# A change to a kernel

A Trainium2 kernel in Tile. Each change is traced through the code before it is run; then its result is given, and at the end why.

## The inputs

From the reference program:

~~~python
D_MODEL = 1024
BATCH = 1
SEQ = 2048
DEPTH = 1
DEC_BATCH = 8
DEC_SEQ = 8
PAST_LEN = 2048
PAGE_SIZE = 128
H_RET = D_MODEL // 256
DK_RET = 128
DV_RET = 128
H_SB = D_MODEL // 128
D_SB = 64
RET_W = H_RET * DV_RET
SB_W = H_SB * D_SB
MIX_W = RET_W + SB_W
IN_W = 4 * RET_W + 3 * SB_W
D_FF = ((8 * D_MODEL // 3 + 127) // 128) * 128
CONV_W = 3
BLOCK = 128
ROPE_BASE = 10000.0
EPS = 1e-6
N_ADA = 6
SB_BIAS_INIT = -8.0
kernel_name = "hymba_retention_stickbreaking_convffn_step"
_drawn_inputs = setup_inputs
def setup_inputs(seed: int = 0) -> dict:
    key = jax.random.key(seed)
    ks = jax.random.split(key, 24)
    f32 = jnp.float32
    n_pages = PAST_LEN // PAGE_SIZE
    n_used = DEC_BATCH * n_pages
    n_phys = n_used + max(1, n_used // 4)
    def nrm(k, shape, s):
        return jax.random.normal(k, shape, f32) * s
    page_table = jax.random.permutation(ks[4], n_phys)[:n_used].reshape(DEC_BATCH, n_pages).astype(jnp.int32)
    return {
        'x_prompt': nrm(ks[0], (BATCH, SEQ, D_MODEL), 1.0),
        'x_sample': nrm(ks[1], (DEC_BATCH, DEC_SEQ, D_MODEL), 1.0),
        'cache_k_pages': nrm(ks[2], (DEPTH, n_phys, PAGE_SIZE, H_SB, D_SB), 1.0),
        'cache_v_pages': nrm(ks[3], (DEPTH, n_phys, PAGE_SIZE, H_SB, D_SB), 1.0),
        'page_table': page_table,
        'state_ret': nrm(ks[5], (DEPTH, DEC_BATCH, H_RET, DK_RET, DV_RET), 0.5),
        'state_conv': nrm(ks[6], (DEPTH, DEC_BATCH, CONV_W - 1, D_FF), 1.0),
        'c_prompt': nrm(ks[7], (BATCH, D_MODEL), 1.0),
        'c_sample': nrm(ks[8], (DEC_BATCH, D_MODEL), 1.0),
        'w_ada': nrm(ks[9], (DEPTH, D_MODEL, N_ADA * D_MODEL), 0.5 * D_MODEL ** -0.5),
        'b_ada': nrm(ks[10], (DEPTH, N_ADA * D_MODEL), 0.02),
        'norm_mix': 1.0 + nrm(ks[11], (DEPTH, D_MODEL), 0.02),
        'w_in': nrm(ks[12], (DEPTH, D_MODEL, IN_W), D_MODEL ** -0.5),
        'ret_gn': 1.0 + nrm(ks[13], (DEPTH, RET_W), 0.02),
        'sb_gn': 1.0 + nrm(ks[14], (DEPTH, SB_W), 0.02),
        'sb_bias': SB_BIAS_INIT + nrm(ks[23], (DEPTH, H_SB), 0.1),
        'w_out': nrm(ks[15], (DEPTH, MIX_W, D_MODEL), MIX_W ** -0.5),
        'norm_ffn': 1.0 + nrm(ks[16], (DEPTH, D_MODEL), 0.02),
        'w_up_gate': nrm(ks[17], (DEPTH, D_MODEL, D_FF), D_MODEL ** -0.5),
        'w_up_val': nrm(ks[18], (DEPTH, D_MODEL, D_FF), D_MODEL ** -0.5),
        'conv_w': nrm(ks[19], (DEPTH, CONV_W, D_FF), CONV_W ** -0.5),
        'conv_b': nrm(ks[20], (DEPTH, D_FF), 0.02),
        'w_down': nrm(ks[21], (DEPTH, D_FF, D_MODEL), D_FF ** -0.5),
        'norm_final': 1.0 + nrm(ks[22], (D_MODEL,), 0.02),
    }
def setup_inputs(seed=0):
    import zlib
    import numpy as np
    out = dict(_drawn_inputs(seed))
    spreads = {}
    factors = {'ret_gn': 8.0,
     'sb_gn': 8.0,
     'sb_bias': 7.2,
     'norm_ffn': 2.92,
     'conv_b': 8.0,
     'norm_final': 2.819}
    for name, (base, spread) in spreads.items():
        noise = np.random.default_rng([zlib.crc32(name.encode()), seed]).standard_normal(out[name].shape)
        drawn = base * np.exp(spread * noise) if base else spread * noise
        out[name] = __import__('jax').numpy.asarray(drawn.astype(out[name].dtype))
    for name, factor in factors.items():
        out[name] = (out[name] * factor).astype(out[name].dtype)
    return out
~~~

## The kernel

This version passes the check below. Parts that the changes do not touch are left out, as marked.

~~~python
import numpy as np
import concourse.bass as bass
from concourse import mybir
F32 = mybir.dt.float32
F32R = mybir.dt.float32r
I32 = mybir.dt.int32
AF = mybir.ActivationFunctionType
ALU = mybir.AluOpType
PSUM = bass.MemoryType.PSUM
DRAM = bass.MemoryType.DRAM
P = 128
D = 1024
KT = D // P
SEQ = 2048
NB = 4
TB = SEQ // NB
NT = TB // P
DB = 8
DS = 8
NS = DB * DS
# ... lines 21 to 24 left out
DFF = 2816
FT = DFF // P
# ... lines 27 to 36 left out
    half = 64
# ... lines 38 to 41 left out
    rot = np.stack(
        [np.concatenate([cos, cos], 0), np.concatenate([-sin, sin], 0)]
    ).astype(f4)
# ... lines 45 to 55 left out
    ident = np.eye(P)
# ... lines 57 to 60 left out
    same = (tok[:, None] // DS) == (tok[None, :] // DS)
# ... lines 62 to 95 left out
        ident=ident, selb=selb, bo2=bo2, sel4=sel4, fold=fold, selp=selp, sels=sels,
# ... lines 97 to 109 left out
class _Stream:
    def __init__(self, gen, total):
        self.gen, self.total, self.got, self.live = gen, float(total), 0.0, True
    def step(self):
        try:
            got = next(self.gen)
        except StopIteration:
            self.live = False
            return True
        if got is None:
            return False
        self.got += got
        return True
def _weave(streams, until=None):
    while any(s.live for s in streams) and (until is None or until.live):
        for s in sorted((s for s in streams if s.live), key=lambda s: s.got / s.total):
            if s.step():
                break
        else:
            raise RuntimeError("streams wait for each other")
def body(tc, I, O):
# ... lines 131 to 133 left out
    done = set()
    def T(pl, shape, dt, tag):
        count[0] += 1
        return pl.tile(shape, dt, tag=tag, name=f"{tag}_{count[0]}")
    def tt(eng, o, a, b, op):
        eng.tensor_tensor(o, a, b, op)
    def f(ap):
        return ap.bitcast(F32)
    def dma(eng, o, i):
        eng.dma_start(f(o) if o.dtype == F32R else o, f(i) if i.dtype == F32R else i)
    def ld(o, i):
        dma(sp, o, i)
    def sv(o, i):
        dma(sp, o, i)
    def split(hi, lo, src):
        act.copy(hi, src)
        tt(dve, lo, src, f(hi), ALU.subtract)
    w_in, w_out = I["w_in"][0], I["w_out"][0]
    w_ug, w_uv, w_dn = I["w_up_gate"][0], I["w_up_val"][0], I["w_down"][0]
    xp = I["x_prompt"][0]
# ... lines 154 to 156 left out
    dram_cm = tc.tile_pool(name="dram", bufs=1, space=DRAM)
    dram = dram_cm.__enter__()
# ... lines 159 to 164 left out
    rq_sc = [T(dram, [HR, P, TB], F32, f"rq{g}") for g in range(NB)]
    rk_sc = [T(dram, [HR, P, TB], F32, f"rk{g}") for g in range(NB)]
    rv_sc = [T(dram, [NT, P, 512], F32, f"rv{g}") for g in range(NB)]
    rg_sc = [T(dram, [NT, P, 512], F32, f"rg{g}") for g in range(NB)]
    rqs_sc = T(dram, [HR, P, NS], F32, "rqs")
    rks_sc = T(dram, [HR, P, NS], F32, "rks")
    rvs_sc = T(dram, [NS, 512], F32, "rvs")
    rgs_sc = T(dram, [NS, 512], F32, "rgs")
    mix_sc = [
# ... lines 174 to 179 stand in the diff
    cp = cp_cm.__enter__()
    con = T(cp, [P, C_SMALL], F32, "con")
    ld(con, I["con"][:, 0:C_SMALL])
    def cc(n, p=P):
        o, w = WHERE[n]
        return con[:p, o : o + w]
    def load_c(pl, n, p=P):
        o, w = WHERE[n]
        t = T(pl, [p, w], F32, "c_" + n)
        ld(t, I["con"][:p, o : o + w])
        return t
    ident = cc("ident")
# ... lines 192 to 195 left out
    coef = [T(cp, [P, KT, 9], F32, f"coef{i}") for i in range(4)]
    bb = T(cp, [P, HS], F32, "bb")
    ld(bb, I["sb_bias"][0].partition_broadcast(P))
    nb = T(cp, [P, HS], F32, "nb")
    dve.tensor_scalar(nb, bb, -1.0, None, ALU.mult)
    vecs = T(cp, [P, 108], F32, "vecs")
    gnm = T(cp, [P, 512], F32, "gnm")
    ld(gnm, I["ret_gn"][0].partition_broadcast(P))
    carry = T(cp, [P, FT, 2], F32, "carry")
# ... lines 205 to 211 stand in the diff
    whl_cm = tc.tile_pool(name="whl", bufs=6)
    wraw, whl, small = wraw_cm.__enter__(), whl_cm.__enter__(), sm_cm.__enter__()
    def psum_pools(nd, nz, na):
        cms = [
            tc.tile_pool(name="psd", bufs=nd, space=PSUM, reuse_waits="tile"),
            tc.tile_pool(name="psz", bufs=nz, space=PSUM, reuse_waits="tile"),
        ]
        if na:
            cms.append(tc.tile_pool(name="psa", bufs=na, space=PSUM))
        return cms, [c.__enter__() for c in cms]
    ps_cms, (psd, psz, psa) = psum_pools(4, 3, 1)
    def pd():
        return T(psd, [P, 512], F32, "d")
    def pz():
        return T(psz, [P, 512], F32, "z")
    def w_split(src, a, b):
        hi = T(whl, [P, a * b], F32R, "whl").rearrange("p (a b) -> p a b", a=a)
        lo = T(whl, [P, a * b], F32R, "whl").rearrange("p (a b) -> p a b", a=a)
        split(hi, lo, src)
        return hi, lo
    def w_fm(src, c0):
        raw = T(wraw, [P, 2048], F32, "raw").rearrange("p (a b) -> p a b", a=8)
        ld(raw, src[:, c0 : c0 + 256].rearrange("(k p) c -> p k c", p=P))
        for m in range(2):
            yield w_split(raw[:, :, m * P : (m + 1) * P], 8, P)
    def w_rows(src, r0, n, c0, pl=None):
# ... lines 238 to 245 left out
    def w_tm(src, r0, n, c0):
        for r, raw in w_rows(src, r0, n, c0):
            for q in range(0, raw.shape[1], 2):
                yield r + q, w_split(raw[:, q : q + 2], 2, 512)
    def mm3(ps, s, m, start, stop):
        (sh, sl), (mh, ml) = s, m
        pe.matmul(ps, sh, mh, start=start, stop=False)
        pe.matmul(ps, sh, ml, start=False, stop=False)
# ... lines 254 to 310 stand in the diff
        act.activation(sq, o, AF.Square)
        yield
        pm = pz()
        for t in range(nt):
            pe.matmul(pm[:w, 2 * t : 2 * t + 2], sq[:, t * w : (t + 1) * w], cc("bo2"), start=True, stop=True)
        ms = T(small, [P, 32], F32, "sbms")
        dve.tensor_copy(ms[:w, : 2 * nt], pm[:w, : 2 * nt])
        r = rstd_of(ms[:w, : 2 * nt], 2 * nt, 1.0 / DH, w)
        r4 = T(small, [P, 4, 4], F32, "sbr4")
        rh = T(small, [P, 32], F32R, "sbrh")
        rv = r[:w, : 2 * nt].rearrange("p (t a) -> p t a", a=2)
        rhv = rh[:w, : 2 * nt].rearrange("p (t a) -> p t a", a=2)
        pool.tensor_copy(rhv, rv)
        pool.tensor_copy(r4[:w, :nt, 0:2], f(rhv))
        tt(pool, r4[:w, :nt, 2:4], rv, f(rhv), ALU.subtract)
        yield
        pt = pz()
        for t in range(nt):
            pe.transpose(pt[:4, t * w : (t + 1) * w], r4[:w, t, :], ident[:w, :w])
        rt = T(pl, [P, n], F32R, "sbsq")[:4]
        act.copy(rt, pt[:4, :n])
# ... lines 332 to 339 stand in the diff
            ("conv_b", V_CB, 22), ("sb_gn", V_SG, 4),
        ):
            src = I[nme][0]
            if nme == "conv_w":
                src = src.rearrange("j (a p) -> (j a) p", p=P)
            else:
                src = src.rearrange("(a p) -> a p", p=P)
            ld(rows[o : o + n, :], src)
        ps = pz()
        pe.transpose(ps[:, :108], rows, ident[:108, :108])
        dve.tensor_copy(vecs, ps[:, :108])
        c9 = T(pl, [P, D], F32, "hx")[:9]
        ld(c9[0:1, :], I["c_prompt"])
        ld(c9[1:9, :], I["c_sample"])
        sg = T(pl, [P, D], F32, "hj")[:9]
        act.activation(sg, c9, AF.Sigmoid)
        tt(dve, c9, c9, sg, ALU.mult)
# ... lines 357 to 364 stand in the diff
        return s9, s18
    def state_rows(pl):
        ps = pz()
        for half in range(2):
            r = T(pl, [P, 2048], F32, "raw")[:16, : DFF // 2]
            ld(r, I["state_conv"][0].rearrange("b j d -> (b j) d")[:, half * (DFF // 2) : (half + 1) * (DFF // 2)])
            for q in range(FT // 2):
                i = half * (FT // 2) + q
                pe.transpose(ps[:, i * 16 : (i + 1) * 16], r[:, q * P : (q + 1) * P], ident[:16, :16])
# ... lines 374 to 376 left out
    def ada(pl, s9, s18, js, whole):
        for j in js:
            ar = T(pl, [P, 512], F32, "ar")[:19]
# ... lines 380 to 386 left out
            else:
                for k0, raw in w_rows(I["w_ada"][0], 0, KT, j * 512):
                    ps = pz()
                    for q in range(0, 4, 2):
                        wt = w_split(raw[:, q : q + 2], 2, 512)
# ... lines 392 to 412 left out
            else:
# ... lines 414 to 420 left out
                ks = slice(half * 4, half * 4 + 4)
# ... lines 422 to 431 left out
    def raw_features(hp):
        xT = T(hp, [P, KT, TB + NS], F32, "xT")
        for i, o, n in TILES + [(NT, TB, NS)]:
# ... lines 435 to 437 left out
            for kh in range(2):
# ... lines 439 to 443 left out
                src = ps[:, : 4 * n].rearrange("p (k t) -> p k t", k=4)
                (act.copy if kh else dve.tensor_copy)(xT[:, kh * 4 : kh * 4 + 4, o : o + n], src)
        return xT
    def modulate(xT, A, B, acts):
        for k in range(KT):
            x = xT[:, k, :]
            dve.tensor_scalar(x[:, :TB], x[:, :TB], A[:, k, 0:1], B[:, k, 0:1], ALU.mult, ALU.add)
            v = x[:, TB:].rearrange("p (b t) -> p b t", b=DB)
# ... lines 452 to 462 stand in the diff
        ld(rt[:, :, :TB], I["rot"][:, :, g * TB : (g + 1) * TB].rearrange("c p t -> p c t"))
        if samp:
# ... lines 465 to 474 stand in the diff
            if samp:
                sv(dst_s.rearrange("c p t -> p c t"), st[:, :, TB:])
        def sb_qk():
            for j2 in range(2):
                for col, sc, ss, isk in ((SQ, q_sc, qs_sc, False), (SK, k_sc, ks_sc, True)):
                    for m, wt in enumerate(w_fm(w_in, col + j2 * 256)):
                        j = 2 * j2 + m
                        st = T(ip, [P, 2, t], F32R, "st")
                        kf = T(ip, [P, t], F32, "kf") if isk else None
# ... lines 484 to 547 left out
        def ret_qk():
            for j2 in range(2):
                for col, sc, ss in ((RQ, rq_sc, rqs_sc), (RK, rk_sc, rks_sc)):
                    for m, wt in enumerate(w_fm(w_in, col + j2 * 256)):
                        h = 2 * j2 + m
                        o = T(ip, [P, t], F32, "kf")
                        for ps, c0, c1 in dense_fm(wt, acts, t):
                            n = c1 - c0
                            sw = T(ip, [P, 512], F32, "hf")
                            act.copy(sw[0:64, :n], ps[64:128, :n])
                            act.copy(sw[64:128, :n], ps[0:64, :n])
                            tt(dve, o[:, c0:c1], ps[:, :n], rt[:, 0, c0:c1], ALU.mult)
                            tt(pool, sw[:, :n], sw[:, :n], rt[:, 1, c0:c1], ALU.mult)
                            tt(dve, o[:, c0:c1], o[:, c0:c1], sw[:, :n], ALU.add)
                        sv(sc[g][h], o[:, :TB])
# ... lines 563 to 583 stand in the diff
            yield from retn()
            yield from stick()
        else:
            yield from stick()
            yield from retn()
    def decode(dp):
        hmask = load_c(dp, "hmask")
        pt32 = T(dp, [1, DB * NPG], I32, "ptab")
# ... lines 592 to 594 left out
        ps = pz()
        pe.matmul(ps[:, 0:1], cc("selb", HS), sbc, start=True, stop=True)
        bias = T(dp, [P, 2], F32, "dbias")
# ... lines 598 to 609 left out
        oT = T(dp, [P, 4, NS], F32, "oT")
# ... lines 611 to 723 left out
        ks = [(pr, sg, bi) for pr in range(DB // 2) for sg in range(7, -1, -1) for bi in range(2)]
# ... lines 725 to 733 left out
        for t in range(len(ks) + 4):
# ... lines 735 to 745 left out
            for _ in range(3):
                if nv < len(vs) and vs[nv][0] < ready:
                    v_step()
                    nv += 1
                    yield 0.45
        while nv < len(vs) + 2:
            v_step()
# ... lines 753 to 761 stand in the diff
        done.add("decode")
    def group_norm(ps, gg, qd, pl, n):
        mv = T(pl, [P, HR, 2], F32, "mv")
        for h in range(HR):
            st = T(pl, [P, 6], F32, "bst")
            dve.bn_stats(st[:n], ps[:n, h * P : (h + 1) * P])
            dve.bn_aggr(mv[:n, h, :], st[:n])
        va = T(pl, [P, HR], F32, "va")
# ... lines 770 to 776 left out
        on = T(pl, [P, 512], F32, "on")
        for h in range(HR):
            act.activation(
                on[:n, h * P : (h + 1) * P], ps[:n, h * P : (h + 1) * P], AF.Identity,
                bias=nm[:n, h : h + 1], scale=r[:n, h : h + 1],
# ... lines 782 to 793 left out
        st = {}
# ... lines 795 to 913 left out
    def attention(blocks, tp):
# ... lines 915 to 957 left out
        def turn(u, kt):
# ... lines 959 to 963 left out
            cs = slice(i0 * P, 512)
# ... lines 965 to 967 left out
        def av(u, kt):
            g, j, a, s = units[u]
            cs = slice(kt * P if s == g else 0, 512)
            if s == g and kt == 0:
                accs[0] = T(psa, [P, 512], F32, "acc")
            for c, m in enumerate(hl.pop((u, kt))):
                pe.matmul(
                    accs[0][:, cs], kv[u][1][:, kt, :], m[:, cs],
                    start=(s == g and kt == 0 and c == 0), stop=(s == 0 and kt == NT - 1 and c == 1),
                )
            if s == 0 and kt == NT - 1:
                if a == 0:
                    o2s[0] = T(tp, [P, 512], F32, "o2")
                lo = T(tp, [P, 512], F32, "sbsq")[:64]
                act.copy(lo, accs[0][64:128, :])
                tt(dve, o2s[0][a * DH : (a + 1) * DH, :], accs[0][0:64, :], lo, ALU.add)
# ... lines 984 to 991 stand in the diff
                sv(mix_sc[g][4 + j][:, c, :], mh[c])
            if j == 3:
                done.add(("attn", g))
        total = 4 * len(units)
        t = 0
        while t < total + 6 or posts:
            if 5 <= t < total + 5:
# ... lines 999 to 1001 left out
            if t < total:
                while ("in", units[t // 4][0]) not in done:
                    yield None
                qk(*divmod(t, 4))
            if posts:
                try:
                    next(posts[0])
                except StopIteration:
# ... lines 1010 to 1100 stand in the diff
                    for ps, c0, c1 in dense_fm(wt, acts, t):
                        tt(dve, u[:, c0:c1], ps[:, : c1 - c0], u[:, c0:c1], ALU.mult)
                    fx = T(fp, [P, 2 * t], F32R, "ff").rearrange("p (c t) -> p c t", c=2)
# ... lines 1104 to 1156 stand in the diff
            acts = [T(ap, [P, 4, 2, TB + NS], F32R, "act") for _ in range(2)]
            modulate(xT, coef[0], coef[1], acts)
            state_rows(hp)
        ins = _Stream(
            chain(in_block(0, acts, ap, ip, True), *[in_block(g, None, ap, ip, False) for g in range(1, NB)]), 650.0
        )
        with tile_pool("dec", 2) as dp0:
            dp = _Bufs(
                dp0,
                dict(page=3, khl=2, vhl=2, aT=12, qsm=1, ksm=1, c_hmask=1, oT=1,
# ... lines 1167 to 1200 stand in the diff
class _Bufs:
    def __init__(self, pool, bufs):
        self.pool, self.bufs = pool, bufs
    def tile(self, shape, dt, tag, name):
        if tag in self.bufs:
            return self.pool.tile(shape, dt, tag=tag, name=name, bufs=self.bufs[tag])
        return self.pool.tile(shape, dt, tag=tag, name=name)
_INS = [
# ... lines 1209 to 1224 left out
def kernel(**inputs):
# ... lines 1226 to 1229 left out
    arrays, ins, outs = {}, {}, {}
# ... lines 1231 to 1233 left out
    for key, a in arrays.items():
        ins[key[3:]] = nc.dram_tensor(key, a.shape, mybir.dt.from_np(a.dtype), kind="ExternalInput").ap()
    for name, shape, _ in _OUTS:
        outs[name] = nc.dram_tensor(f"out_{name}", shape, F32, kind="ExternalOutput").ap()
# ... lines 1238 to 1241 left out
~~~

## The check

Each version is built for the chip and then run in the instruction-level simulator with its race detector on. The run must end, and the outputs must be finite and agree with the reference within bounds. A version can fail by a data race, a semaphore race, a deadlock, NaN or inf, wrong values, a read of memory that it has not written, or a refusal by the build. The simulator fills memory that was never written with NaN and refuses most reads of bytes that still belong to an earlier tile. Tile gives a tile its slot at its first write; tiles of one tag take their slots in the order in which the code first writes them, while other ready work may be reordered; a deadlock over slots is found when the kernel is built.

## Change 1, to the kernel above

~~~diff
--- before.py
+++ after.py
@@ -174,6 +174,7 @@
         [T(dram, [P, 2, TB], F32, f"mx{g}{k}") for k in range(KT)] for g in range(NB)
     ]
     mixs_sc = [T(dram, [P, 2, NS], F32, f"ms{k}") for k in range(KT)]
+    h_sc = [[T(dram, [P, 2, TB], F32, f"h{g}{k}") for k in range(KT)] for g in range(1, NB)]
     gp_sc = [T(dram, [P, D], F32, f"gp{i}") for i in range(2)]
     gs_sc = [T(dram, [NS, D], F32, f"gs{i}") for i in range(2)]
     cp_cm = tc.tile_pool(name="con", bufs=1)
@@ -205,7 +206,6 @@
     pool.memset(carry, 0.0)
     scarry = T(cp, [P, FT, DB, 2], F32, "scarry")
     TILES = [(i, i * P, P) for i in range(NT)]
-    ahead = {}
     V_NM, V_NF, V_CW, V_CB, V_SG = 0, 8, 16, 82, 104
     sm_cm = tc.tile_pool(name="small", bufs=3)
     wraw_cm = tc.tile_pool(name="wraw", bufs=2)
@@ -254,57 +254,83 @@
         pe.matmul(ps, sl, mh, start=False, stop=stop)
     def chunks(t):
         return [(0, 512)] if t == 512 else [(0, 288), (288, 576)]
+    def fm_banks(t):
+        return [(pd() if c0 == 0 else pz(), c0, c1) for c0, c1 in chunks(t)]
+    def fm_chunk(wt, acts, ps, c0, c1):
+        for k in range(KT):
+            a = acts[k // 4][:, k % 4]
+            mm3(ps, (wt[0][:, k, :], wt[1][:, k, :]), (a[:, 0, c0:c1], a[:, 1, c0:c1]), k == 0, k == KT - 1)
     def dense_fm(wt, acts, t):
-        hi, lo = wt
-        out = []
-        for c0, c1 in chunks(t):
-            out.append((pd(), c0, c1))
+        out = fm_banks(t)
         for k in range(KT):
+            a = acts[k // 4][:, k % 4]
             for ps, c0, c1 in out:
                 mm3(
-                    ps[:, : c1 - c0],
-                    (hi[:, k, :], lo[:, k, :]),
-                    (acts[k // 4][:, k % 4, 0, c0:c1], acts[k // 4][:, k % 4, 1, c0:c1]),
-                    k == 0,
-                    k == KT - 1,
+                    ps[:, : c1 - c0], (wt[0][:, k, :], wt[1][:, k, :]), (a[:, 0, c0:c1], a[:, 1, c0:c1]),
+                    k == 0, k == KT - 1,
                 )
         return out
+    def dense_pair(wts, acts, t):
+        outs = [fm_banks(t) for _ in wts]
+        for h in range(2):
+            for wt, out in zip(wts, outs):
+                if t == 512:
+                    fm_chunk(wt, acts, out[0][0][:, h * 256 : h * 256 + 256], h * 256, h * 256 + 256)
+                else:
+                    ps, c0, c1 = out[h]
+                    fm_chunk(wt, acts, ps[:, : c1 - c0], c0, c1)
+        return outs
     def rstd_of(ss, n, scale, p=P):
         t = T(small, [P, 32], F32, "rs_a")
         r = T(small, [P, 32], F32, "rs_b")
         pool.tensor_scalar(t[:p, :n], ss, scale, EPS, ALU.mult, ALU.add)
         tt(pool, r[:p, :n], t[:p, :n], nhalf[:p, :n], ALU.pow)
         return r
+    def row_rstd(x, junks, p=P):
+        ss = T(small, [P, 2], F32, "ss")
+        for c, junk in enumerate(junks):
+            act.activation(junk[:p, :512], x[:p, c * 512 : (c + 1) * 512], AF.Square, accum_out=ss[:p, c : c + 1])
+        return rows_rstd(ss, p)
+    def rows_rstd(ss, p=P):
+        t = T(small, [P, 1], F32, "sst")
+        tt(pool, t[:p], ss[:p, 0:1], ss[:p, 1:2], ALU.add)
+        return rstd_of(t[:p], 1, 1.0 / D, p)
     def row_norm(x, out, junk, p=P):
-        ss = T(small, [P, 1], F32, "ss")
-        act.activation(junk[:p, :], x[:p, :], AF.Square, accum_out=ss[:p])
-        r = rstd_of(ss[:p], 1, 1.0 / D, p)
+        r = row_rstd(x, [junk[:, :512], junk[:, 512:]], p)
         act.activation(out[:p, :], x[:p, :], AF.Copy, scale=r[:p, 0:1])
+    def half_features(x, o, n, kh, A, B, acts, hpool):
+        ks = slice(kh * 4, kh * 4 + 4)
+        ps = pz()
+        for k in range(4):
+            pe.transpose(
+                ps[:, k * n : (k + 1) * n], x[:n, (kh * 4 + k) * P : (kh * 4 + k + 1) * P], ident[:n, :n]
+            )
+        h = T(hpool, [P, 512], F32, "hf")
+        if n == P and kh == 0:
+            v = lambda a: a[:, : 4 * n].rearrange("p (k t) -> p k t", k=4)
+            cf = lambda a: a[:, ks, 0:1].to_broadcast([P, 4, n])
+            tt(dve, v(h), v(ps), cf(A), ALU.mult)
+            tt(dve, v(h), v(h), cf(B), ALU.add)
+        elif n == P:
+            for k in range(4):
+                c = slice(k * P, (k + 1) * P)
+                act.activation(
+                    h[:, c], ps[:, c], AF.Identity, bias=B[:, 4 + k, 0:1], scale=A[:, 4 + k, 0:1]
+                )
+        else:
+            for k in range(4):
+                v = lambda a: a[:, k * n : (k + 1) * n].rearrange("p (b t) -> p b t", b=DB)
+                cf = lambda a: a[:, kh * 4 + k, 1:9].unsqueeze(2).to_broadcast([P, DB, DS])
+                tt(dve, v(h), v(ps), cf(A), ALU.mult)
+                tt(dve, v(h), v(h), cf(B), ALU.add)
+        hi, lo = acts[:, :, 0, o : o + n], acts[:, :, 1, o : o + n]
+        src = h[:, : 4 * n].rearrange("p (k t) -> p k t", k=4)
+        act.copy(hi, src)
+        tt(dve, lo, src, f(hi), ALU.subtract)
     def to_features(x, o, n, A, B, acts, hpool):
         for kh in range(2):
-            ks = slice(kh * 4, kh * 4 + 4)
-            ps = pz()
-            for k in range(4):
-                pe.transpose(
-                    ps[:, k * n : (k + 1) * n], x[:n, (kh * 4 + k) * P : (kh * 4 + k + 1) * P], ident[:n, :n]
-                )
-            h = T(hpool, [P, 512], F32, "hf")
-            if n == P:
-                v = lambda a: a[:, : 4 * n].rearrange("p (k t) -> p k t", k=4)
-                cf = lambda a: a[:, ks, 0:1].to_broadcast([P, 4, n])
-                tt(dve, v(h), v(ps), cf(A), ALU.mult)
-                tt(dve, v(h), v(h), cf(B), ALU.add)
-            else:
-                for k in range(4):
-                    v = lambda a: a[:, k * n : (k + 1) * n].rearrange("p (b t) -> p b t", b=DB)
-                    cf = lambda a: a[:, kh * 4 + k, 1:9].unsqueeze(2).to_broadcast([P, DB, DS])
-                    tt(dve, v(h), v(ps), cf(A), ALU.mult)
-                    tt(dve, v(h), v(h), cf(B), ALU.add)
-            split(
-                acts[kh][:, :, 0, o : o + n], acts[kh][:, :, 1, o : o + n],
-                h[:, : 4 * n].rearrange("p (k t) -> p k t", k=4),
-            )
-    def sb_norm(o, n, pl, gain, out):
+            half_features(x, o, n, kh, A, B, acts[kh], hpool)
+    def sb_norm(o, n, pl, gain, tag):
         w = min(P, n)
         nt = n // w
         sq = T(pl, [P, n], F32, "sbsq")
@@ -332,8 +358,10 @@
         yield
         pb = pz()
         pe.matmul(pb[:, :n], sel4, rt, start=True, stop=True)
+        out = T(pl, [P, n], F32, tag)
         dve.scalar_tensor_tensor(out, o, gain, pb[:, :n], ALU.mult, ALU.mult)
-    def prep(pl):
+        return out
+    def prep(pl, kp):
         rows = T(pl, [108, P], F32, "vrows")
         for nme, o, n in (
             ("norm_mix", V_NM, 8), ("norm_ffn", V_NF, 8), ("conv_w", V_CW, 66),
@@ -357,8 +385,8 @@
         ps = pz()
         for k in range(KT):
             pe.transpose(ps[:, k * 16 : k * 16 + 9], c9[:, k * P : (k + 1) * P], ident[:9, :9])
-        s18 = T(cp, [P, KT, 18], F32R, "s18")
-        s9 = T(cp, [P, KT, 9], F32, "s9")
+        s18 = T(kp, [P, KT, 18], F32R, "s18")
+        s9 = T(kp, [P, KT, 9], F32, "s9")
         pv = ps[:, : KT * 16].rearrange("p (k s) -> p k s", s=16)[:, :, 0:9]
         dve.tensor_copy(s9, pv)
         split(s18[:, :, 0:9], s18[:, :, 9:18], s9)
@@ -452,11 +480,22 @@
             for c, op in ((A, ALU.mult), (B, ALU.add)):
                 tt(pool, v, v, c[:, k, 1:9].unsqueeze(2).to_broadcast([P, DB, DS]), op)
             split(acts[k // 4][:, k % 4, 0, :], acts[k // 4][:, k % 4, 1, :], x)
-    def in_rows(g, ip, i):
-        x = T(ip, [P, D], F32, "xt")
-        ld(x, xp[g * TB + i * P : g * TB + (i + 1) * P, :])
-        row_norm(x, x, T(ip, [P, D], F32, "vst"))
-        return x
+    def features(ip):
+        for g in range(1, NB):
+            for i in range(NT):
+                x = T(ip, [P, D], F32, "xt")
+                ld(x, xp[g * TB + i * P : g * TB + (i + 1) * P, :])
+                r = row_rstd(x, [T(ip, [P, 512], F32, "hf") for _ in range(2)])
+                act.activation(x, x, AF.Copy, scale=r[:, 0:1])
+                hs = [T(ip, [P, 4, 2, P], F32R, "vst") for _ in range(1)]
+                for kh in range(2):
+                    if kh:
+                        hs.append(T(ip, [P, 4, 2, P], F32R, "vst"))
+                    half_features(x, 0, P, kh, coef[0], coef[1], hs[kh], ip)
+                    for k in range(4):
+                        sv(h_sc[g - 1][kh * 4 + k][:, :, i * P : (i + 1) * P], hs[kh][:, k])
+                    yield 0.5
+            done.add(("feat", g))
     def in_block(g, acts, ap, ip, samp):
         t = TB + (NS if samp else 0)
         rt = T(ip, [P, 2, t], F32, "rot")
@@ -465,10 +504,11 @@
             ld(rt[:, :, TB:], I["rot"][:, :, SEQ:].rearrange("c p t -> p c t"))
         tiles = TILES + ([(NT, TB, NS)] if samp else [])
         if acts is None:
+            while ("feat", g) not in done:
+                yield None
             acts = [T(ap, [P, 4, 2, t], F32R, "act") for _ in range(2)]
-            for i, o, n in tiles:
-                to_features(ahead.pop((g, i), None) or in_rows(g, ip, i), o, n, coef[0], coef[1], acts, ip)
-                yield 1.0
+            for k in range(KT):
+                ld(acts[k // 4][:, k % 4], h_sc[g - 1][k])
         cost = 10.4 * t / 512
         def put(dst, dst_s, st):
             sv(dst.rearrange("c p t -> p c t"), st[:, :, :TB])
@@ -563,21 +603,13 @@
                         if samp:
                             sv(ss[h], o[:, TB:])
                         yield cost / 2
-        def look_ahead():
-            if g + 1 < NB:
-                for i in range(2):
-                    ahead[(g + 1, i)] = in_rows(g + 1, ip, i)
         def stick():
             yield from sb_qk()
-            if g == NB - 1:
-                look_ahead()
             yield from token_major(SV, fin_v)
             done.add(("in", g))
         def retn():
             yield from ret_qk()
             yield from token_major(RV, fin_rv)
-            if g < NB - 1:
-                look_ahead()
             yield from token_major(RG, fin_rg)
             done.add(("ret", g))
         if g == NB - 1:
@@ -753,9 +785,7 @@
             nv += 1
             yield 0.45
         for j in range(4):
-            m = T(dp, [P, NS], F32, "dm")
-            for _ in sb_norm(oT[:, j, :], NS, dp, vecs[:, V_SG + j : V_SG + j + 1], m):
-                yield 0.2
+            m = yield from steps(sb_norm(oT[:, j, :], NS, dp, vecs[:, V_SG + j : V_SG + j + 1], "dm"), 0.2)
             mh = T(dp, [P, 2, NS], F32R, "dmh")
             split(mh[:, 0], mh[:, 1], m)
             sv(mixs_sc[4 + j], mh)
@@ -984,8 +1014,7 @@
                 if a == 1:
                     posts.append(post(g, j, o2s[0]))
         def post(g, j, o2):
-            m = T(tp, [P, 512], F32, "sbm")
-            yield from sb_norm(o2, 512, tp, vecs[:, V_SG + j : V_SG + j + 1], m)
+            m = yield from sb_norm(o2, 512, tp, vecs[:, V_SG + j : V_SG + j + 1], "sbsq")
             mh = [T(tp, [P, 512], F32R, "ahl") for _ in range(2)]
             split(mh[0], mh[1], m)
             for c in range(2):
@@ -1010,91 +1039,123 @@
                     posts.pop(0)
             t += 1
             yield 1.3
-    def mlp(g, ap, fp, samp):
+    def out_block(g, pools, fp, samp):
         t = TB + (NS if samp else 0)
-        tiles = [(i, i * P, P) for i in range(NT)] + ([(NT, TB, NS)] if samp else [])
+        tiles = TILES + ([(NT, TB, NS)] if samp else [])
         cost = 10.4 * t / 512
         while ("attn", g) not in done or ("rdone", g) not in done:
             yield None
-        def load_g(i):
-            gm = T(fp, [P, D], F32, "gp")
-            ld(gm, gp_sc[i])
-            gs = None
-            if samp:
-                gs = T(fp, [NS, D], F32, "gs")
-                ld(gs, gs_sc[i])
-            return gm, gs
-        gms = load_g(0)
-        acts = [T(ap, [P, 4, 2, t], F32R, "act") for _ in range(2)]
+        ap, xpool, later = pools()
+        gates = [load_g(0, half, fp, samp and xpool) for half in range(2)]
+        acts = [T(ap, [P, 4, 2, TB], F32R, "act") for _ in range(2)]
         for k in range(KT):
-            ld(acts[k // 4][:, k % 4, :, :TB], mix_sc[g][k])
-            if samp:
-                ld(acts[k // 4][:, k % 4, :, TB:], mixs_sc[k])
-        x2 = []
+            ld(acts[k // 4][:, k % 4], mix_sc[g][k])
+        if samp:
+            smix = T(xpool, [P, KT, 2, NS], F32R, "smix")
+            for k in range(KT):
+                ld(smix[:, k], mixs_sc[k])
+        def mix(k, c, i, o):
+            return acts[k // 4][:, k % 4, c, o : o + P] if i < NT else smix[:, k, c]
+        x2, ss = [], []
         for i, o, n in tiles:
-            x = T(fp, [P, D], F32, "x2")
+            x = T(xpool, [P, 1024], F32, "ff")
             ld(x[:n], xp[g * TB + o : g * TB + o + n, :] if i < NT else xs)
             x2.append(x)
-        def residual(pss, gate, half):
-            cs = slice(half * 512, half * 512 + 512)
-            for i, o, n in tiles:
-                tmp = T(fp, [P, 512], F32, "hf")
-                gt = gate[0] if i < NT else gate[1]
-                tt(dve, tmp[:n], pss[i][:n, :], gt[:n, cs], ALU.mult)
-                tt(pool, x2[i][:n, cs], x2[i][:n, cs], tmp[:n], ALU.add)
+            ss.append(T(small, [P, 2], F32, f"os{i}"))
+        xn = []
         for half in range(2):
-            pss = [pd() for _ in tiles]
+            pss = [pd() if i < NT else pz() for i, _, _ in tiles]
             for k0, (hi, lo) in w_tm(w_out, 0, KT, half * 512):
                 for k in range(k0, k0 + 2):
                     for i, o, n in tiles:
                         mm3(
-                            pss[i][:n, :],
-                            (acts[k // 4][:, k % 4, 0, o : o + n], acts[k // 4][:, k % 4, 1, o : o + n]),
-                            (hi[:, k - k0, :], lo[:, k - k0, :]),
+                            pss[i][:n, :], (mix(k, 0, i, o), mix(k, 1, i, o)), (hi[:, k - k0, :], lo[:, k - k0, :]),
                             k == 0, k == KT - 1,
                         )
                 yield cost / 2
-            residual(pss, gms, half)
+            cs = slice(half * 512, half * 512 + 512)
+            for i, o, n in tiles:
+                residual(pss[i], gates[half][i == NT], x2[i], half, n, fp, dve if half else pool)
+                if half == 0:
+                    junk = T(fp, [P, 512], F32, "hf")
+                    act.activation(junk[:n], x2[i][:n, cs], AF.Square, accum_out=ss[i][:n, 0:1])
+                else:
+                    x = T(fp, [P, 1024], F32, "ff")
+                    act.activation(x[:n, :512], x2[i][:n, cs], AF.Square, accum_out=ss[i][:n, 1:2])
+                    r = rows_rstd(ss[i], n)
+                    act.activation(x[:n, :512], x2[i][:n, :512], AF.Copy, scale=r[:n, 0:1])
+                    dve.tensor_scalar(x[:n, 512:], x2[i][:n, 512:], r[:n, 0:1], None, ALU.mult)
+                    xn.append(x)
+        if later:
+            ap = later()
         acts = [T(ap, [P, 4, 2, t], F32R, "act") for _ in range(2)]
         for i, o, n in tiles:
-            xn = T(fp, [P, 2 * t], F32, "ff")
-            row_norm(x2[i], xn[:, :D], xn[:, :D], n)
-            to_features(xn, o, n, coef[2], coef[3], acts, fp)
+            to_features(xn[i], o, n, coef[2], coef[3], acts, fp)
             yield 1.0
-        gfs = load_g(1)
+        return acts, x2
+    def load_g(i, half, fp, spool):
+        cs = slice(half * 512, half * 512 + 512)
+        gm = T(fp, [P, 512], F32, "gp")
+        ld(gm, gp_sc[i][:, cs])
+        gs = None
+        if spool:
+            gs = T(spool, [P, 512], F32, "gs")[:NS]
+            ld(gs, gs_sc[i][:, cs])
+        return gm, gs
+    def residual(ps, gate, x2, half, n, fp, eng):
+        cs = slice(half * 512, half * 512 + 512)
+        tmp = T(fp, [P, 512], F32, "hf")
+        tt(dve, tmp[:n], ps[:n, :], gate[:n, :], ALU.mult)
+        tt(eng, x2[:n, cs], x2[:n, cs], tmp[:n], ALU.add)
+    def ffn_block(g, acts, x2, fp, samp, after=None):
+        t = TB + (NS if samp else 0)
+        tiles = TILES + ([(NT, TB, NS)] if samp else [])
+        cost = 10.4 * t / 512
+        gfs = [load_g(1, half, fp, samp and fp) for half in range(2)]
+        got = None
+        def gate(fi, outs):
+            cw = lambda j: vecs[:, V_CW + j * FT + fi : V_CW + j * FT + fi + 1]
+            cb = vecs[:, V_CB + fi : V_CB + fi + 1]
+            a = T(fp, [P, 2 + TB + (DB * 10 if samp else 0)], F32, "a")
+            c = T(fp, [P, t], F32, "c")
+            pool.tensor_copy(a[:, 0:2], carry[:, fi, :])
+            if samp:
+                a3 = a[:, 2 + TB :].rearrange("p (b t) -> p b t", b=DB)
+                pool.tensor_copy(a3[:, :, 0:2], scarry[:, fi])
+            for ps, c0, c1 in outs:
+                p1 = min(c1, TB)
+                if p1 > c0:
+                    act.copy(a[:, 2 + c0 : 2 + p1], ps[:, : p1 - c0])
+                if c1 > TB:
+                    act.copy(a3[:, :, 2:10], ps[:, TB - c0 : c1 - c0].rearrange("p (b t) -> p b t", b=DB))
+                act.activation(c[:, c0:c1], ps[:, : c1 - c0], AF.Identity, bias=cb, scale=cw(2))
+            pool.tensor_copy(carry[:, fi, :], a[:, TB : TB + 2])
+            for j in (1, 0):
+                dve.scalar_tensor_tensor(c[:, :TB], a[:, j : j + TB], cw(j), c[:, :TB], ALU.mult, ALU.add)
+            if samp:
+                pool.tensor_copy(scarry[:, fi], a3[:, :, 8:10])
+                c3 = c[:, TB:].rearrange("p (b t) -> p b t", b=DB)
+                for j in (1, 0):
+                    dve.scalar_tensor_tensor(c3, a3[:, :, j : j + DS], cw(j), c3, ALU.mult, ALU.add)
+            act.activation(a[:, :t], c, AF.Sigmoid)
+            tt(pool, c, c, a[:, :t], ALU.mult)
+            return c
         for f0, f1 in PARTS:
             ffs = {}
+            last = f1 == FT
             for fa in range(f0, f1, 2):
                 us = []
-                for m, wt in enumerate(w_fm(w_ug, fa * P)):
-                    fi = fa + m
-                    cw = lambda j: vecs[:, V_CW + j * FT + fi : V_CW + j * FT + fi + 1]
-                    cb = vecs[:, V_CB + fi : V_CB + fi + 1]
-                    a = T(fp, [P, 2 + TB + (DB * 10 if samp else 0)], F32, "a")
-                    c = T(fp, [P, t], F32, "c")
-                    pool.tensor_copy(a[:, 0:2], carry[:, fi, :])
-                    if samp:
-                        a3 = a[:, 2 + TB :].rearrange("p (b t) -> p b t", b=DB)
-                        pool.tensor_copy(a3[:, :, 0:2], scarry[:, fi])
-                    for ps, c0, c1 in dense_fm(wt, acts, t):
-                        p1 = min(c1, TB)
-                        if p1 > c0:
-                            act.copy(a[:, 2 + c0 : 2 + p1], ps[:, : p1 - c0])
-                        if c1 > TB:
-                            act.copy(a3[:, :, 2:10], ps[:, TB - c0 : c1 - c0].rearrange("p (b t) -> p b t", b=DB))
-                        act.activation(c[:, c0:c1], ps[:, : c1 - c0], AF.Identity, bias=cb, scale=cw(2))
-                    pool.tensor_copy(carry[:, fi, :], a[:, TB : TB + 2])
-                    for j in (1, 0):
-                        dve.scalar_tensor_tensor(c[:, :TB], a[:, j : j + TB], cw(j), c[:, :TB], ALU.mult, ALU.add)
-                    if samp:
-                        pool.tensor_copy(scarry[:, fi], a3[:, :, 8:10])
-                        c3 = c[:, TB:].rearrange("p (b t) -> p b t", b=DB)
-                        for j in (1, 0):
-                            dve.scalar_tensor_tensor(c3, a3[:, :, j : j + DS], cw(j), c3, ALU.mult, ALU.add)
-                    act.activation(a[:, :t], c, AF.Sigmoid)
-                    tt(pool, c, c, a[:, :t], ALU.mult)
-                    us.append(c)
-                    yield cost / 2
+                if fa == 0:
+                    wts = list(w_fm(w_ug, 0))
+                    for m, outs in enumerate(dense_pair(wts, acts, t)):
+                        us.append(gate(m, outs))
+                    yield cost
+                else:
+                    for m, wt in enumerate(w_fm(w_ug, fa * P)):
+                        us.append(gate(fa + m, dense_fm(wt, acts, t)))
+                        yield cost / 2
+                if samp:
+                    conv_state(fa, fp)
                 for m, wt in enumerate(w_fm(w_uv, fa * P)):
                     fi = fa + m
                     u = us[m]
@@ -1104,53 +1165,74 @@
                     split(fx[:, 0], fx[:, 1], u)
                     ffs[fi] = fx
                     yield cost / 2
+            def one(pss, tile, fi, w, q):
+                i, o, n = tile
+                mm3(
+                    pss[i][:n, :],
+                    (ffs[fi][:, 0, o : o + n], ffs[fi][:, 1, o : o + n]),
+                    (w[0][:, q, :], w[1][:, q, :]),
+                    fi == f0, fi == f1 - 1,
+                )
             for half in range(2):
-                pss = [pd() for _ in tiles]
-                for q0, (hi, lo) in w_tm(w_dn, f0, f1 - f0, half * 512):
-                    for fi in range(f0 + q0, f0 + q0 + 2):
-                        for i, o, n in tiles:
-                            mm3(
-                                pss[i][:n, :],
-                                (ffs[fi][:, 0, o : o + n], ffs[fi][:, 1, o : o + n]),
-                                (hi[:, fi - f0 - q0, :], lo[:, fi - f0 - q0, :]),
-                                fi == f0, fi == f1 - 1,
-                            )
-                    yield cost / 2
-                residual(pss, gfs, half)
-        nfb = T(fp, [P, D], F32, "gp")
-        ld(nfb, I["norm_final"].partition_broadcast(P))
+                if last and half and after is not None:
+                    got = yield from after
+                pss = [pd() if i < NT else pz() for i, _, _ in tiles]
+                if last and half:
+                    wts = list(w_tm(w_dn, f0, f1 - f0, half * 512))
+                    for tile in tiles:
+                        for q0, w in wts:
+                            for q in range(2):
+                                one(pss, tile, f0 + q0 + q, w, q)
+                        yield cost * (f1 - f0) / 4 / len(tiles)
+                        residual(pss[tile[0]], gfs[half][tile[0] == NT], x2[tile[0]], half, tile[2], fp, dve)
+                else:
+                    for q0, w in w_tm(w_dn, f0, f1 - f0, half * 512):
+                        for q in range(2):
+                            for tile in tiles:
+                                one(pss, tile, f0 + q0 + q, w, q)
+                        yield cost / 2
+                    for i, o, n in tiles:
+                        residual(pss[i], gfs[half][i == NT], x2[i], half, n, fp, pool)
+        nfs = [T(fp, [P, 512], F32, "gp") for _ in range(2)]
+        for half in range(2):
+            ld(nfs[half], I["norm_final"][half * 512 : half * 512 + 512].partition_broadcast(P))
         for i, o, n in tiles:
             y = T(fp, [P, 2 * t], F32, "ff")
-            ss = T(small, [P, 1], F32, "ss")
-            act.activation(y[:n, :D], x2[i][:n], AF.Square, accum_out=ss[:n])
-            r = rstd_of(ss[:n], 1, 1.0 / D, n)
-            dve.scalar_tensor_tensor(y[:n, :D], x2[i][:n], r[:n, 0:1], nfb[:n], ALU.mult, ALU.mult)
+            r = row_rstd(x2[i], [y[:, :512], y[:, 512:]], n)
+            for half in range(2):
+                cs = slice(half * 512, half * 512 + 512)
+                dve.scalar_tensor_tensor(y[:n, cs], x2[i][:n, cs], r[:n, 0:1], nfs[half][:n], ALU.mult, ALU.mult)
             sv(O["y_prompt"][g * TB + o : g * TB + o + n, :] if i < NT else O["y_sample"], y[:n, :D])
         yield 1.0
-    def conv_state(fp):
-        for i in range(0, FT, 4):
-            n = min(4, FT - i)
-            s = T(fp, [18, 512], F32, "cvs")
-            ps = pz()
-            for q in range(n):
-                cs = T(small, [P, 18], F32, "cvc")
-                pool.tensor_copy(cs[:, 0:2], carry[:, i + q, :])
-                pool.tensor_copy(cs[:, 2:18], scarry[:, i + q].rearrange("p b j -> p (b j)"))
-                pe.transpose(ps[:18, q * P : (q + 1) * P], cs, ident)
-            act.copy(s[:, : n * P], ps[:18, : n * P])
-            sv(O["conv_state_prompt"][:, i * P : (i + n) * P], s[0:2, : n * P])
-            sv(
-                O["conv_state_sample"].rearrange("b j d -> (b j) d")[:, i * P : (i + n) * P], s[2:18, : n * P]
-            )
+        return got
+    def conv_state(fi, fp):
+        s = T(fp, [P, 512], F32, "hf")
+        ps = pz()
+        for q in range(2):
+            cs = T(small, [P, 18], F32, "cvc")
+            pool.tensor_copy(cs[:, 0:2], carry[:, fi + q, :])
+            pool.tensor_copy(cs[:, 2:18], scarry[:, fi + q].rearrange("p b j -> p (b j)"))
+            pe.transpose(ps[:18, q * P : (q + 1) * P], cs, ident)
+        act.copy(s[:18, : 2 * P], ps[:18, : 2 * P])
+        cs = slice(fi * P, (fi + 2) * P)
+        sv(O["conv_state_prompt"][:, cs], s[0:2, : 2 * P])
+        sv(O["conv_state_sample"].rearrange("b j d -> (b j) d")[:, cs], s[2:18, : 2 * P])
+    def steps(gen, cost):
+        while True:
+            try:
+                next(gen)
+            except StopIteration as e:
+                return e.value
+            yield cost
     def chain(*gens):
         for g in gens:
             yield from g
     tile_pool = lambda name, bufs=1: tc.tile_pool(name=name, bufs=bufs, reuse_waits="tile")
     with tile_pool("act1", 2) as ap, tile_pool("in1", 2) as ip0:
-        ip = _Bufs(ip0, dict(xt=2, rot=1, hf=3, st=2, kf=2, vst=1, ar=1))
+        ip = _Bufs(ip0, dict(xt=2, rot=1, hf=3, st=2, kf=2, vst=1, ar=1, s9=1, s18=1))
         with tile_pool("head", 2) as hp0:
             hp = _Bufs(hp0, dict(hx=3, hj=1, xT=1, vrows=1, raw=4, ar=2))
-            s9, s18 = prep(hp)
+            s9, s18 = prep(hp, ip)
             xT = raw_features(hp)
             for _ in ada(hp, s9, s18, (2, 0, 3, 1), True):
                 pass
@@ -1167,34 +1249,48 @@
                      tm=1, sbsq=1, dm=1, dmh=1, ptab=1, sbc=1, dbias=1, m8n=1),
             )
             rest = _Stream(ada(ip, s9, s18, (4, 5, 6, 7, 8, 9, 10, 11), False), 60.0)
+            feat = _Stream(features(ip), 9.0)
             side = _Stream(decode(dp), 300.0)
-            _weave([ins, side, rest], side)
+            _weave([ins, feat, side, rest], side)
         with tile_pool("ret", 1) as rp0, tile_pool("att0", 2) as tp0:
             rp = _Bufs(rp0, dict(qT=2, kT=1, rv=2, rg=2, scd=2, km=1, on=2, S=2, bst=4, mv=2, nm=2, va=2))
-            tp = _Bufs(tp0, dict(aq=1, abe=6, aom=2, ahl=4, o2=1, sbsq=1, sbm=1))
+            tp = _Bufs(tp0, dict(aq=1, abe=6, aom=2, ahl=4, o2=1, sbsq=1))
             ins.total, ins.got = 650.0 - ins.got, 0.0
             _weave([
                 ins,
+                feat,
                 rest,
                 _Stream(chain(retention_sample(rp), retention(rp)), 100.0),
                 _Stream(attention([0], tp), 45.0),
             ])
-    with tile_pool("act2", 2) as ap, tile_pool("att", 2) as tp0, tile_pool("mlp") as fp0:
-        tp = _Bufs(tp0, dict(abe=8, aom=2, ahl=6, o2=2, sbsq=1, sbm=1))
-        fp = _Bufs(fp0, dict(x2=4, ff=7, hf=3, a=2, c=3, gp=2))
-        _weave([
-            _Stream(chain(*[mlp(g, ap, fp, False) for g in range(3)]), 1270.0),
-            _Stream(attention([1, 2, 3], tp), 460.0),
-        ])
-    for c in reversed(ps_cms):
-        c.__exit__(None, None, None)
-    ps_cms, (psd, psz) = psum_pools(6, 2, 0)
-    with tile_pool("act3", 2) as ap, tile_pool("mlp3") as fp0:
-        fp = _Bufs(fp0, dict(x2=5, ff=9, hf=4, a=2, c=4, cvs=2, gp=3, gs=2))
-        for _ in mlp(3, ap, fp, True):
+    right = lambda name, bufs=1: tc.tile_pool(name=name, bufs=bufs, side="right", reuse_waits="tile")
+    att_cm, act3_cm, x3_cm = right("att", 2), right("act3", 2), right("x3")
+    tp = _Bufs(att_cm.__enter__(), dict(abe=8, aom=2, ahl=6, o2=2, sbsq=1))
+    with tile_pool("mlp") as fp0:
+        fp = _Bufs(fp0, dict(ff=12, hf=3, a=2, c=3, gp=3))
+        act2_cm = tile_pool("act2", 2)
+        ap = act2_cm.__enter__()
+        def mid_pools():
+            return ap, fp, None
+        def last_pools():
+            att_cm.__exit__(None, None, None)
+            return ap, _Bufs(x3_cm.__enter__(), dict(ff=5, gs=2)), last_acts
+        def last_acts():
+            act2_cm.__exit__(None, None, None)
+            return act3_cm.__enter__()
+        state = []
+        def mlps():
+            st = yield from out_block(0, mid_pools, fp, False)
+            for g in range(3):
+                nxt = out_block(g + 1, last_pools if g == 2 else mid_pools, fp, g == 2)
+                st = yield from ffn_block(g, *st, fp, False, nxt)
+            state.append(st)
+        _weave([_Stream(mlps(), 1230.0), _Stream(attention([1, 2, 3], tp), 430.0)])
+    with tile_pool("mlp3") as fp0:
+        fp = _Bufs(fp0, dict(ff=9, hf=4, a=2, c=4, gp=2, gs=2))
+        for _ in ffn_block(3, *state[0], fp, True):
             pass
-        conv_state(fp)
-    for c in reversed(ps_cms):
+    for c in (act3_cm, x3_cm, *reversed(ps_cms)):
         c.__exit__(None, None, None)
     for c in (sm_cm, whl_cm, wraw_cm, cp_cm, dram_cm):
         c.__exit__(None, None, None)
~~~

### Trace

1. Hunks in order.
- `h_sc`: 24 new DRAM tiles. `ahead` is removed.
- `dense_fm`: chunk 0 goes to a `d` bank, chunk 1 to a `z` bank. `dense_pair`, `fm_chunk` are new.
- `row_rstd`/`rows_rstd`: `ss` becomes [P, 2], plus `sst`. `half_features` is split out of `to_features`.
- `sb_norm` allocates its own output, tag `sbsq` in attention, `dm` in decode.
- `s9`/`s18` move to `ip`.
- `features` fills `h_sc`; `in_block` reads it.
- `mlp` becomes `out_block` + `ffn_block`. `x2` and `xn` use tag `ff`; gates become half-width `gp`.
- `conv_state` runs per feature pair, in `hf`.
- Pools: `att`, `x3`, `act3` on the right; `act2` closes early. PSUM stays 4 + 3 + 1.

2. `dense_fm` with t = 576 gives chunks (0,288) and (288,576): one `d` and one `z`, each at most 512 fp32. `dense_pair` at t = 512 writes columns 0:256 of two banks, then 256:512. Its second `k == 0` start clears the written bits of the whole bank, as the Trainium skill says of the zero region, but not data. Columns 0:256 are already complete by then, so nothing is overwritten. At t = 576 it takes two `d` and two `z` out of 4 and 3.

3. `features`: does every byte of `h_sc` get written before its load? For g = 1, i = 0, kh = 0 the tile `hs[0]` is [P, 4, 2, 128]; `half_features` with o = 0, n = 128 writes hi to index 0 and lo to index 1 for all four k. `sv(h_sc[g - 1][kh * 4 + k][:, :, i * P : (i + 1) * P], hs[kh][:, k])` stores them. Over i = 0..3 and kh = 0, 1 all 8 tiles of 512 columns are covered; g = 3 lands in `h_sc[2]`. `done.add(("feat", g))` comes after the last store and `in_block` yields None until then, so Tile sees writes before the read.

4. `vst` has one slot. `hs[1]` is created only when `if kh:` holds, after the stores of `hs[0]`, so its slot frees through those DMAs. The two `hf` junk tiles are written and never read, releasing at once; the later `h` fits in three slots. For kh = 1 the ScalarE affine uses `A[:, 4 + k, 0:1]`, the right coefficients, reading PSUM, which ScalarE may do. GpSimd gets no PSUM operand here.

5. `sb_norm` in attention: `sq`, `rt`, `out` share the single `sbsq` slot. `out` is written by `scalar_tensor_tensor(out, o, gain, pb...)`, which needs `pb` only, and the matmul into `pb` is the last reader of `rt`. Could `lo` of the next head come between and close a cycle? With `o2=1`, a next-pair `lo` ahead of `out` would wait for the old `o2`, which only `out` releases. The count: the post is queued at t0 and stepped the same turn; three yields give steps at t0, t0+1, t0+2 and t0+3, the last emitting `out` and the split. A unit is four turns, so the next `lo` (a = 0, kt = 3) is at t0+4. `out` comes first by one turn, and the cycle is absent.

6. Decode: `m = yield from steps(...)` returns `e.value`, the `dm` tile. `s9`/`s18` live in `ip`, open through both weaves where `rest` reads `s18`.

7. `out_block` values. x2 loads, then half 0 and half 1 residuals; `ss[i]` columns 0 and 1 are both written before `rows_rstd`. The `Square` junk in `x[:n, :512]` is overwritten by the scaled copy, and `x[:n, 512:]` by VectorE. All 1024 columns are set before `to_features`. The sample tile uses `smix[:, k, c]` of 64 columns, loaded from `mixs_sc`; `gates[half][True]` is `gs` with 64 rows.

8. `gp=3`: when `after` runs, `gfs[0]` has had its last read (last part, half 0), so `gfs[1]` plus two gates make three. Then `nfs` takes the gates' slots. In `mlp3`, `gp=2` holds `gfs`, then `nfs`, whose loads wait for the residuals already emitted.

9. `ff=12`: does the early `out_block` run out? `PARTS` is left out. Held during `after`: 4 x2 of g, the last part's ffs, 4 x2 of g+1. A last part of 4 fills exactly 12; a last part of 6 would make 14, and x2 of g+1 would wait for down matmuls whose `d` banks wait for those same residuals. The old `ff=7` limits a part to 6 and even pairs of 22 leave a 4 somewhere; the printed lines do not show where.

10. With a last part of 4, the four `xn` exceed 12. Who frees slots? The half 1 down matmuls free ffs. They need `d` banks, released by `out_block`'s half 1 residuals, which precede `xn` and do not read it; and four `whl` tiles of six, free after w_out. None depends on `xn` or `to_features`, so they are ready work that the scheduler may bring forward. At g = 2 there are five `xn` beside 4 + 4, one over, freed likewise. So no cycle under that part size.

11. The tile-by-tile loop lists all `w_tm` pairs first: two pairs for 4 rows, or three for 6, at most six `whl` tiles. It fits.

12. Pools. `last_pools` exits `att` only after `("attn", 3)`, set by the last post, after which attention emits nothing. `act2` lies above `mlp` on the left and exits first; `act3` opens above `x3` on the right, and both exit in reverse. With act2 open: mlp about 72 KB, act2 32 KB, x3 28 KB, weights 40 KB; this is far from 208 KiB. Later `act3` is 36 KB in place of act2.

13. `conv_state(fa, fp)` follows both `gate` calls of the pair, so `carry` and `scarry` for fa and fa+1 are current; the 11 pairs cover 2816 columns. It uses one `z` bank and the 18 rows that are written. `row_rstd` on `y` uses two 512 slices of a 1152-wide tile. In bounds.

14. PSUM in the last block: `pss` takes four `d` and one `z`; the next half's tiles follow the residuals that free them.

15. Weighing: no wrong index, unwritten read or illegal operand appears. The riskiest new access is `xn` in the full `ff` tag, closed by the down matmuls that `wts = list(w_tm(w_dn, f0, f1 - f0, half * 512))` feeds, given a last part of 4; next is `out` in the single `sbsq` slot, closed by the four-turn count. If it fails, a slot deadlock is the likeliest. The forecast is a pass.

Verdict before the run: it passes the check (chance of passing: 77 in 100).

### Result

The version passed the check.

## Why change 1 passed

A near version deadlocked:

~~~text
DeadlockException: Deadlock detected!
Tile gp_4091_20347 (needed by I-20348, InstDMACopy from kernel.py::143) is waiting for a slot of tag 'gp' of pool 'mlp' (bufs=1); all of that tag's slots are held by gp_3033_15550.
Tile a_4404_21679 (needed by I-21681, InstTensorCopy from kernel.py::1116) is waiting for a slot of tag 'a' of pool 'mlp' (bufs=2); all of that tag's slots are held by a_4340_21418, a_4342_21428.
Tile raw_4333_21310 (needed by I-21311, InstDMACopy from kernel.py::143) is waiting for a slot of tag 'raw' of pool 'wraw' (bufs=2); all of that tag's slots are held by raw_4200_20791, raw_4277_21105.
[cut]
~~~

From that version to this one (the hunks that bear on the fault; 6 others are left out):

~~~diff
--- before.py
+++ after.py
@@ -1046,11 +1046,15 @@
         while ("attn", g) not in done or ("rdone", g) not in done:
             yield None
-        ap, xpool = pools()
-        gates = load_g(0, fp, samp, "ff")
-        acts = [T(ap, [P, 4, 2, t], F32R, "act") for _ in range(2)]
+        ap, xpool, later = pools()
+        gates = [load_g(0, half, fp, samp and xpool) for half in range(2)]
+        acts = [T(ap, [P, 4, 2, TB], F32R, "act") for _ in range(2)]
         for k in range(KT):
-            ld(acts[k // 4][:, k % 4, :, :TB], mix_sc[g][k])
-            if samp:
-                ld(acts[k // 4][:, k % 4, :, TB:], mixs_sc[k])
+            ld(acts[k // 4][:, k % 4], mix_sc[g][k])
+        if samp:
+            smix = T(xpool, [P, KT, 2, NS], F32R, "smix")
+            for k in range(KT):
+                ld(smix[:, k], mixs_sc[k])
+        def mix(k, c, i, o):
+            return acts[k // 4][:, k % 4, c, o : o + P] if i < NT else smix[:, k, c]
         x2, ss = [], []
         for i, o, n in tiles:
@@ -1074,5 +1076,5 @@
             cs = slice(half * 512, half * 512 + 512)
             for i, o, n in tiles:
-                residual(pss[i], gates[i == NT], x2[i], half, n, fp, dve if half else pool)
+                residual(pss[i], gates[half][i == NT], x2[i], half, n, fp, dve if half else pool)
                 if half == 0:
                     junk = T(fp, [P, 512], F32, "hf")
@@ -1090,16 +1094,17 @@
             yield 1.0
         return acts, x2
-    def load_g(i, fp, samp, tag):
-        gm = T(fp, [P, D], F32, "gp")
-        ld(gm, gp_sc[i])
+    def load_g(i, half, fp, spool):
+        cs = slice(half * 512, half * 512 + 512)
+        gm = T(fp, [P, 512], F32, "gp")
+        ld(gm, gp_sc[i][:, cs])
         gs = None
-        if samp:
-            gs = T(fp, [P, 1024], F32, tag)[:NS]
-            ld(gs, gs_sc[i])
+        if spool:
+            gs = T(spool, [P, 512], F32, "gs")[:NS]
+            ld(gs, gs_sc[i][:, cs])
         return gm, gs
     def residual(ps, gate, x2, half, n, fp, eng):
         cs = slice(half * 512, half * 512 + 512)
         tmp = T(fp, [P, 512], F32, "hf")
-        tt(dve, tmp[:n], ps[:n, :], gate[:n, cs], ALU.mult)
+        tt(dve, tmp[:n], ps[:n, :], gate[:n, :], ALU.mult)
         tt(eng, x2[:n, cs], x2[:n, cs], tmp[:n], ALU.add)
     def ffn_block(g, acts, x2, fp, samp, after=None):
@@ -1107,5 +1112,5 @@
         tiles = TILES + ([(NT, TB, NS)] if samp else [])
         cost = 10.4 * t / 512
-        gfs = load_g(1, fp, samp, "gs")
+        gfs = [load_g(1, half, fp, samp and fp) for half in range(2)]
         got = None
         def gate(fi, outs):
@@ -1180,5 +1185,5 @@
                                 one(pss, tile, f0 + q0 + q, w, q)
                         yield cost * (f1 - f0) / 4 / len(tiles)
-                        residual(pss[tile[0]], gfs[tile[0] == NT], x2[tile[0]], half, tile[2], fp, dve)
+                        residual(pss[tile[0]], gfs[half][tile[0] == NT], x2[tile[0]], half, tile[2], fp, dve)
                 else:
                     for q0, w in w_tm(w_dn, f0, f1 - f0, half * 512):
@@ -1257,24 +1265,31 @@
             ])
     right = lambda name, bufs=1: tc.tile_pool(name=name, bufs=bufs, side="right", reuse_waits="tile")
-    att_cm, act3_cm, x3_cm = right("att", 2), right("act3", 2), right("x3", 5)
+    att_cm, act3_cm, x3_cm = right("att", 2), right("act3", 2), right("x3")
     tp = _Bufs(att_cm.__enter__(), dict(abe=8, aom=2, ahl=6, o2=2, sbsq=1))
-    with tile_pool("act2", 2) as ap, tile_pool("mlp") as fp0:
-        fp = _Bufs(fp0, dict(ff=12, hf=3, a=2, c=3, gp=1))
+    with tile_pool("mlp") as fp0:
+        fp = _Bufs(fp0, dict(ff=12, hf=3, a=2, c=3, gp=3))
+        act2_cm = tile_pool("act2", 2)
+        ap = act2_cm.__enter__()
+        def mid_pools():
+            return ap, fp, None
         def last_pools():
             att_cm.__exit__(None, None, None)
-            return act3_cm.__enter__(), x3_cm.__enter__()
+            return ap, _Bufs(x3_cm.__enter__(), dict(ff=5, gs=2)), last_acts
+        def last_acts():
+            act2_cm.__exit__(None, None, None)
+            return act3_cm.__enter__()
         state = []
         def mlps():
-            st = yield from out_block(0, lambda: (ap, fp), fp, False)
+            st = yield from out_block(0, mid_pools, fp, False)
             for g in range(3):
-                nxt = out_block(g + 1, last_pools if g == 2 else lambda: (ap, fp), fp, g == 2)
+                nxt = out_block(g + 1, last_pools if g == 2 else mid_pools, fp, g == 2)
                 st = yield from ffn_block(g, *st, fp, False, nxt)
             state.append(st)
         _weave([_Stream(mlps(), 1230.0), _Stream(attention([1, 2, 3], tp), 430.0)])
     with tile_pool("mlp3") as fp0:
-        fp = _Bufs(fp0, dict(ff=9, hf=4, a=2, c=4, gp=2))
+        fp = _Bufs(fp0, dict(ff=9, hf=4, a=2, c=4, gp=2, gs=2))
         for _ in ffn_block(3, *state[0], fp, True):
             pass
-    for c in (x3_cm, act3_cm, *reversed(ps_cms)):
+    for c in (act3_cm, x3_cm, *reversed(ps_cms)):
         c.__exit__(None, None, None)
     for c in (sm_cm, whl_cm, wraw_cm, cp_cm, dram_cm):
~~~

The place where this version could most easily have broken is tag `gp` in pool `mlp`, because `got = yield from after` runs the next `out_block` before the last half of `ffn_block`'s down projection.

In the near version `gp=1` and `load_g` filled one full-width tile. `gfs` was still needed by the half 1 `residual`, which the code writes after `after`. The gate tile of the next `out_block` therefore waited for that residual. The residual needs down matmuls into `d` banks. Those banks are written first by `out_block`'s `pss`, and they are released only by residuals that read the waiting gate. The message gives the `gp` part: `gp_4091_20347` waits and `gp_3033_15550` holds the only slot. That the holder is `gfs` is likely, since the message does not name its role. The `a` and `raw` waits are likely consequences.

Here `load_g(1, half, fp, samp and fp)` makes half-width tiles, and `gfs[half]` lets `gfs[0]` be released by the last part's half 0 residual, written before `after`. Then `gfs[1]` plus two gates make three, and `gp=3` holds them. The deciding rule is that a slot comes back only after the last access of its tile, read or write, here a read. Tile found the near version's deadlock while building, so no program reached a chip.

The trace in hindsight. The forecast was right. Step 8 decided it: recounted, one `gfs` half plus two gate halves is three, equal to `gp=3`. It found the tag that deadlocked in the near version, though step 15 ranked `xn` in `ff` as riskiest.

One inference in step 9 is false: even parts of at most 6 need not leave a 4, since 6 + 6 + 6 + 2 + 2 is also 22. Two phrases are loose. In step 5 the call that writes `out` needs `o` and `gain` as well as `pb`, and the step's own cycle argument uses that read of `o`. In step 12 the four figures sum to 172 KB and leave out the pools `con` and `small`, so "far from 208 KiB" is too strong. Steps 9 and 10 otherwise recount as 4 + 4 + 4 = 12, with four more `xn` waiting. They rested on the left-out `PARTS` and a guessed last part of 4. Step 5's count of turns also leans on left-out lines of `attention`.

The result settles the doubt about an `ff` or `sbsq` deadlock in this build. It does not show the size of the last part.

To carry over. When a change starts the next block before the current block's last readers, count for each tag the tiles held across that point. Check whether the new tile's users also hold PSUM banks that the old tile's last reader needs.
